# A change to a kernel

A Trainium2 kernel in Tile for eight cores. Each change is traced through the code before it is run; then its result is given, and at the end why.

## The inputs

From the reference program:

~~~python
D_MODEL = 2048
BATCH = 1
SEQ = 512
DEPTH = 1
D_MIX = D_MODEL
SSD_WIDTH = D_MIX // 2
ATT_WIDTH = D_MIX - SSD_WIDTH
SSD_HEAD_DIM = 64
SSD_HEADS = SSD_WIDTH // SSD_HEAD_DIM
SSD_GROUPS = 2
SSD_STATE = 128
SSD_CHUNK = 128
CONV_WIDTH = 4
CONV_CH = SSD_WIDTH + 2 * SSD_GROUPS * SSD_STATE
ATT_HEAD_DIM = 64
ATT_HEADS = ATT_WIDTH // ATT_HEAD_DIM
ATT_KV_HEADS = 4
ATT_GROUP = ATT_HEADS // ATT_KV_HEADS
KV_WIDTH = ATT_KV_HEADS * ATT_HEAD_DIM
CMP_BLOCK = 32
CMP_STRIDE = 16
CMP_HIDDEN = 256
SEL_BLOCK = 64
N_SELECT = 16
WINDOW = 512
Q_BLOCK = 128
N_BRANCH = 3
ROPE_THETA = 500000.0
ROPE_DIM = ATT_HEAD_DIM // 4
D_FF = -((-8 * D_MODEL) // (3 * 256)) * 256
NORM_EPS = 1e-6
NEG_INF = -1e30
FORCE_SCORE = 1e4
IN_WIDTHS = (SSD_WIDTH, CONV_CH, SSD_HEADS, ATT_WIDTH, KV_WIDTH, KV_WIDTH, KV_WIDTH, KV_WIDTH, KV_WIDTH, KV_WIDTH, ATT_HEADS * N_BRANCH)
D_IN = sum(IN_WIDTHS)
kernel_name = 'hymba_ssd_nsa_hybrid_block'
_drawn_inputs = setup_float32
def setup_float32(seed: int = 0) -> dict:
    key = jax.random.key(0)
    k = jax.random.split(key, 24)
    f32 = jnp.float32
    L = DEPTH
    def dense(kk, shape, fan_in):
        return jax.random.normal(kk, shape, f32) * fan_in ** -0.5
    def gain(kk, shape):
        return 1.0 + 0.05 * jax.random.normal(kk, shape, f32)
    dt = jnp.exp(jax.random.uniform(k[5], (L, SSD_HEADS), f32, math.log(1e-3), math.log(1e-1)))
    return {
        'x': jax.random.normal(k[0], (BATCH, SEQ, D_MODEL), f32),
        'attn_norm_w': gain(k[1], (L, D_MODEL)),
        'w_in': dense(k[2], (L, D_MODEL, D_IN), D_MODEL),
        'conv_w': dense(k[3], (L, CONV_WIDTH, CONV_CH), CONV_WIDTH),
        'conv_b': 0.01 * jax.random.normal(k[4], (L, CONV_CH), f32),
        'dt_bias': dt + jnp.log(-jnp.expm1(-dt)),
        'a_log': jnp.log(jax.random.uniform(k[6], (L, SSD_HEADS), f32, 1.0, 16.0)),
        'd_skip': 1.0 + 0.1 * jax.random.normal(k[7], (L, SSD_HEADS), f32),
        'ssd_norm_w': gain(k[8], (L, SSD_WIDTH)),
        'cmp_w1_k': dense(k[9], (L, CMP_BLOCK * ATT_HEAD_DIM, CMP_HIDDEN), CMP_BLOCK * ATT_HEAD_DIM),
        'cmp_w2_k': dense(k[10], (L, CMP_HIDDEN, ATT_HEAD_DIM), CMP_HIDDEN),
        'cmp_w1_v': dense(k[11], (L, CMP_BLOCK * ATT_HEAD_DIM, CMP_HIDDEN), CMP_BLOCK * ATT_HEAD_DIM),
        'cmp_w2_v': dense(k[12], (L, CMP_HIDDEN, ATT_HEAD_DIM), CMP_HIDDEN),
        'cmp_pe_k': 0.1 * jax.random.normal(k[13], (L, CMP_BLOCK, ATT_HEAD_DIM), f32),
        'cmp_pe_v': 0.1 * jax.random.normal(k[14], (L, CMP_BLOCK, ATT_HEAD_DIM), f32),
        'w_out': dense(k[15], (L, D_MIX, D_MODEL), D_MIX),
        'ffn_norm_w': gain(k[16], (L, D_MODEL)),
        'w_gate': dense(k[17], (L, D_MODEL, D_FF), D_MODEL),
        'w_up': dense(k[18], (L, D_MODEL, D_FF), D_MODEL),
        'w_down': dense(k[19], (L, D_FF, D_MODEL), D_FF),
        'final_norm_w': gain(k[20], (D_MODEL,)),
    }
def setup_float32(seed=0):
    import zlib
    import numpy as np
    out = dict(_drawn_inputs(seed))
    spreads = {}
    factors = {'conv_b': 6.661, 'cmp_pe_k': 33.153, 'cmp_pe_v': 3.48}
    for name, (base, spread) in spreads.items():
        noise = np.random.default_rng([zlib.crc32(name.encode()), seed]).standard_normal(out[name].shape)
        drawn = base * np.exp(spread * noise) if base else spread * noise
        out[name] = jnp.asarray(drawn.astype(out[name].dtype))
    for name, factor in factors.items():
        out[name] = (out[name] * factor).astype(out[name].dtype)
    return out
def setup_inputs():
    return {k: jnp.asarray(v).astype(jnp.bfloat16) for k, v in setup_float32(0).items()}
~~~

## The kernel

This version passes the check below. Parts that the changes do not touch are left out, as marked.

~~~python
import numpy as np
import ml_dtypes
from concourse import mybir
import concourse.bass as bass
BF = mybir.dt.bfloat16
F32 = mybir.dt.float32
ACT = mybir.ActivationFunctionType
ALU = mybir.AluOpType
AX = mybir.AxisListType
ALL = [list(range(8))]
EIGHT = ("core_a", "core_b", "hbm")
NEG = -float(2.0 ** 99)
# ... lines 13 to 26 left out
def _consts():
    bf = ml_dtypes.bfloat16
    ident = np.eye(128, dtype=np.float32)
# ... lines 30 to 46 left out
    end = np.arange(31) * 16 + 31
    cm = np.where(end[None, :] <= t[:, None], 0.0, NEG)
    cmq = np.zeros((128, 4, 32), np.float32)
# ... lines 50 to 58 left out
    cb = np.concatenate([a for _, a in packs], axis=1).astype(bf)
    upper = np.where(i[:, None] <= i[None, :], 1.0, 0.0).astype(np.float32)
    valid = (i >= 31).astype(np.float32)[:, None]
    cf = np.concatenate([ident, upper, valid, np.full((128, 4), -0.5, np.float32)], axis=1).astype(np.float32)
    return cb, off, cf, ident.astype(bf)
def kernel(tc, ins, outs):
    nc = tc.nc
    V, S, G, T, SP = nc.vector, nc.scalar, nc.gpsimd, nc.tensor, nc.sync
    E = mybir.EngineType
    cb_np, off, cf_np, id_np = _consts()
    cb_d = nc.inline_tensor(cb_np, name="cbf")
    cf_d = nc.inline_tensor(cf_np, name="cfp")
# ... lines 71 to 80 stand in the diff
        def big(shape, name):
            return pmm.tile(shape, F32, name=name, tag="mm")
        def att(shape, name):
            return pat.tile(shape, F32, name=name, tag="at")
        def med(shape, dt, name):
            return psm.tile(shape, dt, name=name, tag="sm")
        def xch(shape, dt, name):
            return pxc.tile(shape, dt, name=name, tag="xc")
        def run(gen):
            for _ in gen:
                pass
        def weave(*gens):
            live = list(gens)
            while live:
                for x_ in list(live):
                    if next(x_, "end") == "end":
                        live.remove(x_)
        def seq(*gens):
            for x_ in gens:
                yield from x_
        def gate(tile, dep):
            V.tensor_copy(tile, dep)
        def collect(dsts, srcs, pats, key):
            with tc.collective(replica_groups=ALL, shared_outs=list(dsts), sems=len(dsts)) as cc:
                ns = [cc.remote_dma_broadcast_einops(d, s_, remote_sem=sm_, **{key: p_}) for d, s_, p_, sm_ in zip(dsts, srcs, pats, cc.sems)]
                for d, n, sm_ in zip(dsts, ns, cc.sems):
                    cc.wait_inc(sm_, n, acquire=[d])
        def ag(dst, src):
            collect([dst], [src], ["R p f -> S p R f"], "repeat")
        S.preload_act_table_set(EXPSET)
        idt = sb.tile([128, 128], BF, name="idt")
        rowsa = sb.tile([128, 128], BF, name="rowsa")
        V.memset(rowsa[:], 0.0)
        xq = sb.tile([128, 1024], BF, name="xq")
        SP.dma_start(out=xq[:], in_=ins["x"][0][bass.ds((pid // 2) * 128, 128), bass.ds(c2 * 1024, 1024)])
        SP.dma_start(out=idt[:], in_=id_d[:, :])
        SP.dma_start(out=rowsa[0:8, :], in_=ins["attn_norm_w"][0].rearrange("(k p) -> k p", p=128)[bass.ds(c2 * 8, 8), :])
# ... lines 118 to 124 stand in the diff
            c = 0
# ... lines 126 to 132 stand in the diff
        valid = cf[:, 256:257]
        mhalf = cf[:, 257:261]
        ident = idt[:]
        upad = {}
        for nm in "BCX":
            u = arp.tile([128, 515], BF, name="u" + nm, offset=125216 + 3072 + 1056 * "BCX".index(nm))
            V.memset(u[:, 0:3], 0.0)
            upad[nm] = u
        vpad = sb.tile([128, 4, 2, 2, 128], BF, name="vpad")
        vcmp = sb.tile([128, 2, 128], BF, name="vcmp")
        kcmp = sb.tile([128, 2, 31], BF, name="kcmp")
        kpad = sb.tile([128, 2, 2, 512], BF, name="kpad")
        pcz = sb.tile([128, 2, 2, 128], BF, name="pcz")
        prevp = sb.tile([128, 4, 2, 128], BF, name="prevp")
        xdtp = sb.tile([128, 2, 2, 2, 128], BF, name="xdtp")
        hidk = sb.tile([128, 2, 31], BF, name="hidk")
        hidv = sb.tile([128, 2, 128], BF, name="hidv")
        kcvc = sb.tile([128, 512], BF, name="kcvc")
        ksw = sb.tile([128, 512], BF, name="ksw")
        hO = sb.tile([128, 2, 512], F32, name="hO")
# ... lines 153 to 160 left out
        payBb = payB[:].bitcast(BF)
# ... lines 162 to 172 left out
        V.tensor_tensor(out=payA[:], in0=xtp[0][:], in1=anwf[:, 0:4].unsqueeze(2).broadcast_to([128, 4, 128]), op=ALU.mult)
        V.tensor_tensor(out=payBb[:, 0:512].rearrange("p (k t) -> p k t", k=4), in0=xtp[1][:], in1=anwf[:, 4:8].unsqueeze(2).broadcast_to([128, 4, 128]), op=ALU.mult)
        xa = arp.tile([128, 8, 512], BF, name="xa", offset=0)
        xb = arp.tile([128, 8, 257], F32, name="xb", offset=8192)
        collect([xa[:], xb[:]], [payA[:].rearrange("p k t -> p (k t)"), payB[:]], ["R p f -> S p R f"] * 2, "repeat")
        xav = xa[:].rearrange("p (t c) f -> p c t f", c=2)
        xbv = xb[:].bitcast(BF).rearrange("p (t c) f -> p c t f", c=2)
        def xTv(c, kk, ts):
            if kk < 4:
# ... lines 182 to 191 stand in the diff
                           ("cwC", cwv[:, bass.ds(1280 + g * 128, 128)], 4), ("cbC", cbv[:, bass.ds(1280 + g * 128, 128)], 1),
                           ("cwX", cwv[:, bass.ds(pid * 128, 128)], 4), ("cbX", cbv[:, bass.ds(pid * 128, 128)], 1),
                           ("pek", ins["cmp_pe_k"][0].rearrange("(t q) d -> t (q d)", q=2), 16), ("pev", ins["cmp_pe_v"][0].rearrange("(t q) d -> t (q d)", q=2), 16),
                           ("snw", ins["ssd_norm_w"][:, :], 1),
                           ("fnw", ins["ffn_norm_w"][0].rearrange("(k p) -> k p", p=128), 2),
                           ("lnw", ins["final_norm_w"].rearrange("(k p) -> k p", p=128), 2)):
# ... lines 198 to 207 stand in the diff
            return cb[0:rows, o:o + w]
        ones = C("ones")
        dtal = sb.tile([128, 4], BF, name="dtal")
        dskip = sb.tile([128, 1], BF, name="dskip")
        w1 = {}
        w2 = sb.tile([128, 2, 192], BF, name="w2")
        xo = sb.tile([128, 4, 256], BF, name="xo")
# ... lines 215 to 233 stand in the diff
        GOFF = {("g", 0): (80160, 256), ("u", 0): (88352, 256), ("g", 256): (96544, 384), ("u", 256): (108832, 384)}
        def load_gu(lo, dep):
            for n in "gu":
                o_, w_ = GOFF[n, lo]
                t = wgu[n, lo] = arp.tile([128, 16, w_], BF, name=f"w{n}{lo}", offset=o_)
                if n == "g":
                    gate(t[0:1, 0, 0:1], dep)
                for kk in range(2):
                    SP.dma_start(out=t[:, 8 * kk:8 * kk + 8], in_=ins["w_gate" if n == "g" else "w_up"][0].rearrange("(k p) c -> p k c", p=128)[:, 8 * kk:8 * kk + 8, lo:lo + w_])
# ... lines 243 to 246 left out
        def rsqrt(dst, src, n, w):
            tmp = sb.tile([128, w], F32, name="rs_tmp", tag="rs_tmp", bufs=2)
            V.tensor_scalar(out=tmp[:], in0=src, scalar1=1.0 / n, scalar2=EPS, op0=ALU.mult, op1=ALU.add)
            G.tensor_tensor(out=dst, in0=tmp[:], in1=mhalf[:, 0:w], op=ALU.pow)
        def rbcast(r, nt, nm):
            p = xch([128, nt * 128], F32, "rbp" + nm)
            for t in range(nt):
                T.matmul(p[:, t * 128:t * 128 + 128], lhsT=r[:, t:t + 1].broadcast_to([128, 128]), rhs=identf, start=True, stop=True)
            b = sb.tile([128, nt * 128], F32, name="rb" + nm)
            V.tensor_copy(b[:], p[:])
            return b
        def silu(dst, xh, shape, P=128):
            t = sb.tile(shape, BF, name="th", tag=f"th{shape[1]}", bufs=2)
            S.activation(t[0:P], xh, ACT.Tanh)
            V.scalar_tensor_tensor(out=dst, in0=t[0:P], scalar=1.0, in1=xh, op0=ALU.add, op1=ALU.mult)
        def proj(nm, p, ts):
            for i, (c, kk) in enumerate(KO):
                T.matmul(p, lhsT=wt[nm][:, c * 8 + kk, :], rhs=xTv(c, kk, ts), start=i == 0, stop=i == 15)
                if i % 4 == 3:
                    yield
        def flat(p):
            return p[:].rearrange("p t f -> p (t f)")
# ... lines 269 to 301 stand in the diff
        V.tensor_copy(vec[:], vecp[:])
        def vcol(nm):
            return vec[:, ro[nm][0]:ro[nm][0] + ro[nm][1]]
        convw = {c: vcol("cw" + c) for c in "BCX"}
        convb = {c: vcol("cb" + c) for c in "BCX"}
        snw, fnw, lnw = vcol("snw"), vcol("fnw"), vcol("lnw")
        dgs = {}
        for nm in "BCX":
            dg = arp.tile([128, 4, 128], BF, name="dg" + nm, offset=125216 + 1024 * "BCX".index(nm))
# ... lines 311 to 316 stand in the diff
            V.tensor_tensor(out=upad["X"][:, 3:515], in0=flat(p), in1=rb[:], op=ALU.mult)
            yield
        def g_z():
            p = big([128, 4, 128], "pj_z")
            yield from proj("z", p[:], ALLT)
            zh = sb.tile([128, 512], BF, name="zh", tag="xh", bufs=2)
            V.scalar_tensor_tensor(out=zh[:], in0=flat(p), scalar=0.5, in1=rb[:], op0=ALU.mult, op1=ALU.mult)
            yield
            zs = sb.tile([128, 512], BF, name="zs")
            silu(zs[:], zh[:], [128, 512])
            D0["zs"] = zs
# ... lines 328 to 334 stand in the diff
            xh = sb.tile([128, 512], BF, name="xh", tag="xh", bufs=2)
            V.tensor_scalar(out=xh[:], in0=p[:], scalar1=convb[nm][:, 0:1], scalar2=0.5, op0=ALU.add, op1=ALU.mult)
            yield
            c = sb.tile([128, 512], BF, name=f"c{nm}")
            silu(c[:], xh[:], [128, 512])
            D0["c" + nm] = c
            yield
        dt = sb.tile([128, 4, 2], F32, name="dt")
        adt = sb.tile([128, 4, 2], F32, name="adt")
        gates = sb.tile([128, 4, 6], F32, name="gates")
# ... lines 345 to 363 left out
        def g_ssd(hf):
            c0 = 256 * hf
# ... lines 366 to 380 left out
            last = ap[:, :, :, 127].rearrange("p h c -> p c h")
# ... lines 382 to 433 left out
            for c in range(2):
                ci = 2 * hf + c
                sl = slice(c * 128, c * 128 + 128)
                for h in range(2):
                    T.matmul(yp[:, sl], lhsT=xd_[:, c, h, :], rhs=mt[:, h, sl], start=h == 0, stop=ci == 0 and h == 1)
                if ci:
                    for h in range(2):
                        T.matmul(yp[:, sl], lhsT=prevp[:, ci, h, :], rhs=cx[:, h, sl], start=False, stop=h == 1)
# ... lines 442 to 448 stand in the diff
            V.tensor_tensor(out=yz[:], in0=ysk[:], in1=D0["zs"][:, c0:c0 + 256], op=ALU.mult)
            S.activation(payt[:].bitcast(BF)[:, 0:256], yz[:], ACT.Copy, scale=snw[:, 0:1])
            sq = sb.tile([128, 256], BF, name=f"sq{hf}", tag="sq")
            S.activation(sq[:], yz[:], ACT.Square)
            yield
            p = xch([128, 2], F32, f"ysq{hf}")
            for t in range(2):
                T.matmul(p[:, t:t + 1], lhsT=sq[:, t * 128:t * 128 + 128], rhs=ones[:, 0:1], start=True, stop=True)
            V.tensor_copy(payt[:, 256:258], p[:])
            yield
        def rope(keep, p, dsts):
            a = sb.tile([128, 512], BF, name="ra", tag="ra")
            b = sb.tile([128, 512], BF, name="rbb", tag="rbb")
            V.tensor_tensor(out=b[:], in0=keep[:], in1=C("cos"), op=ALU.mult)
            V.tensor_tensor(out=a[:], in0=p[:], in1=C("sin"), op=ALU.mult)
            for lo, hi, dst in dsts:
                V.tensor_tensor(out=dst, in0=a[lo:hi], in1=b[lo:hi], op=ALU.add)
        def g_qrope():
            p = att([128, 512], "rpq")
            T.matmul(p[:], lhsT=C("swap"), rhs=q[:], start=True, stop=True)
# ... lines 469 to 482 stand in the diff
                for par in range(2):
                    for h_ in range(2):
# ... lines 485 to 624 stand in the diff
            H[hf]["mixA"] = arp.tile([128, 8, 258], F32, name=f"mixA{hf}", offset=24608 + 8256 * hf)
            ag(H[hf]["mixA"][:], payt[:])
        def g_wout(hf):
# ... lines 628 to 655 stand in the diff
            H[hf]["pay2t"] = pay2t
            pay2 = pay2t[:].bitcast(BF)
            hsq = sb.tile([128, 2, 256], BF, name=f"hsq{hf}", tag="s1k", bufs=5)
            S.activation(hsq[:], hs, ACT.Square)
            for m in range(2):
                V.tensor_scalar(out=pay2[:, m * 256:m * 256 + 256], in0=hO[:, m, c0:c0 + 256], scalar1=fnw[:, m:m + 1], scalar2=None, op0=ALU.mult)
            yield
            p = xch([128, 2], F32, f"hsp{hf}")
# ... lines 664 to 671 left out
        def g_gu(hf, js):
# ... lines 673 to 676 left out
            for j in js:
                w = 128 if j < 5 else 64
                p = big([128, 2, 256], f"gu{hf}{j}")
                if j < 5:
                    lo = 0 if j < 2 else 256
# ... lines 682 to 708 left out
                aT.append(a)
        out = outs[0][0]
        PCS = [(0, 128), (128, 128), (256, 128), (384, 64), (448, 64)]
        F = {}
        def g_down(pc):
            t0, n = PCS[pc]
            aT = H[t0 // 256]["aT"]
            l0 = t0 % 256
# ... lines 717 to 723 stand in the diff
                        T.matmul(p[:, mi, :], lhsT=wd[:, j, m * 128:m * 128 + 128], rhs=aT[j][:, l0:l0 + n], start=j == 0, stop=j == 5)
                if mg % 2:
                    S.copy(stg[:, mg * mp:mg * mp + mp, :], p[:])
                else:
                    V.tensor_copy(stg[:, mg * mp:mg * mp + mp, :], p[:])
                yield
            rcv = arp.tile([128, 8, 2, n], BF, name=f"rcv{pc}", offset=65824 + 4096 * (pc % 2))
            collect([rcv[:]], [stg[:]], ["R p (S m) t -> S p R m t"], "rearrange")
            F[pc] = rcv
        def g_fin1(pc):
# ... lines 734 to 751 left out
            p2 = xch([128, 1], F32, f"fsp{pc}")
# ... lines 753 to 760 left out
        def g_fin2(pc):
# ... lines 762 to 764 left out
            fs = sb.tile([128, 1], F32, name=f"fs{pc}")
            V.reduce_sum(fs[0:n], fat[0:n, :, 128:129].rearrange("p r t -> p t r"), axis=AX.X)
            tmp = sb.tile([128, 1], F32, name=f"ft{pc}")
            V.tensor_scalar(out=tmp[0:n], in0=fs[0:n], scalar1=1.0 / 2048, scalar2=EPS, op0=ALU.mult, op1=ALU.add)
            rf = sb.tile([128, 1], F32, name=f"rf{pc}")
            G.tensor_tensor(out=rf[0:n], in0=tmp[0:n], in1=mhalf[0:n, 0:1], op=ALU.pow)
            fin = arp.tile([128, 8, 256], BF, name=f"fin{pc}", offset=32928 + 4096 * (pc % 2))
# ... lines 772 to 785 stand in the diff
        mixsend(1)
        run(g_gu(0, range(0, 2)))
        weave(g_gu(0, range(2, 4)), g_wout(1))
        wd = arp.tile([128, 6, 2048], BF, name="wd", offset=0)
        gate(wd[0:1, 0, 0:1], H[1]["pay2t"][:].bitcast(BF)[0:1, 0:1])
        V.memset(wd[64:128, 5, :], 0.0)
        for k in range(5):
            SP.dma_start(out=wd[:, k, :], in_=ins["w_down"][0][k * 128:k * 128 + 128, :])
        SP.dma_start(out=wd[0:64, 5, :], in_=ins["w_down"][0][640:704, :])
# ... lines 795 to 811 left out
~~~

## The check

Each version is built for the chip and then run in the instruction-level simulator with its race detector on. The run must end, and the outputs must be finite and agree with the reference within bounds. A version can fail by a data race, a semaphore race, a deadlock, NaN or inf, wrong values, a read of memory that it has not written, or a refusal by the build. The simulator fills memory that was never written with NaN and refuses most reads of bytes that still belong to an earlier tile. Tile gives a tile its slot at its first write; tiles of one tag take their slots in the order in which the code first writes them, while other ready work may be reordered; a deadlock over slots is found when the kernel is built. The race detector takes semaphore waits and drains, with what follows from them, as order. Queue order serves between TensorE's matmuls and transposes, except in the row-tile case below; on another engine it does not order a compute instruction's write after an earlier compute instruction's read, whatever the distance. It also counts as data races, when nothing orders them, two engines on one PSUM bank and 32-partition quadrant, reads included; two matmuls from different row tiles of one tiling mode into one bank and quadrant; and two Pool instructions in which different Q7 cores both read or both write the same 16 partitions, the cores being counted from each operand's start partition. A wait on an engine's compute instruction covers its earlier compute instructions. Most reads of SBUF or PSUM bytes last written under another tensor's name are refused, padding included.

## Change 1, to the kernel above

~~~diff
--- before.py
+++ after.py
@@ -71,10 +71,10 @@
     id_d = nc.inline_tensor(id_np, name="idp")
     pid = SP.partition_id()
     g, kvh, c2, sel = pid // 4, pid // 2, pid % 2, (pid // 2) % 2
-    pt_, pv, pa = T.partition_id(), V.partition_id(), S.partition_id()
+    pt_, pv = T.partition_id(), V.partition_id()
     with tc.sbuf_pool(name="ar", bufs=1) as arp, tc.sbuf_pool(name="sb", bufs=1) as sb, \
-            tc.psum_pool(name="pmm", bufs=3) as pmm, \
-            tc.psum_pool(name="pat", bufs=2) as pat, \
+            tc.psum_pool(name="pmm", bufs=2) as pmm, \
+            tc.psum_pool(name="pat", bufs=3) as pat, \
             tc.psum_pool(name="psm", bufs=2) as psm, \
             tc.psum_pool(name="pxc", bufs=1) as pxc, \
             tc.manual_schedule(engines={E.PE, E.DVE, E.Activation, E.SP}):
@@ -118,7 +118,7 @@
         cf = sb.tile([128, cf_np.shape[1]], F32, name="cf")
         wv = ins["w_in"][0].rearrange("(k p) c -> p k c", p=128)
         wt = {}
-        WOFF = {"kv": (16416, 128), "q": (20512, 128), "bc": (24608, 128), "X": (28704, 128), "vt": (32800, 72), "z": (35104, 128)}
+        WOFF = {"ksw": (16416, 128), "q": (20512, 128), "bc": (24608, 128), "X": (28704, 128), "tok": (32800, 136), "kcvc": (37152, 128), "z": (41248, 128)}
         for nm, (o_, w_) in WOFF.items():
             wt[nm] = arp.tile([128, 16, w_], BF, name="w_" + nm, offset=o_)
         def wload(nm, parts):
@@ -126,7 +126,7 @@
             for st, n in parts:
                 SP.dma_start(out=wt[nm][:, :, c:c + n], in_=wv[:, :, bass.ds(st, n)])
                 c += n
-        wload("kv", [(3600 + c2 * 512 + kvh * 64, 64), (3856 + c2 * 768 + kvh * 64, 64)])
+        wload("ksw", [(4112 + kvh * 64, 64), (4624 + kvh * 64, 64)])
         SP.dma_start(out=cf[:], in_=cf_d[:, :])
         identf = cf[:, 0:128]
         upper = cf[:, 128:256]
@@ -182,10 +182,8 @@
                 return xav[:, c, ts, kk * 128:kk * 128 + 128]
             return xbv[:, c, ts, (kk - 4) * 128:(kk - 4) * 128 + 128]
         KO = [(c, kk) for kk in range(8) for c in range(2)]
-        gate(wt["vt"][0:1, 0, 0:1], payBb[0:1, 0:1])
-        wload("vt", [(2560 + pid * 2, 2), (5136 + pid * 6, 6), (4368 + c2 * 512 + kvh * 64, 64)])
+        gate(wt["q"][0:1, 0, 0:1], payBb[0:1, 0:1])
         wload("q", [(2576 + pid * 128, 128)])
-        wload("bc", [(2048 + sel * 256 + g * 128, 128)])
         r0, ro = 0, {}
         cwv, cbv = ins["conv_w"][0], ins["conv_b"]
         for nm, src, n in (("cwB", cwv[:, bass.ds(1024 + g * 128, 128)], 4), ("cbB", cbv[:, bass.ds(1024 + g * 128, 128)], 1),
@@ -198,10 +196,8 @@
             SP.dma_start(out=rows[r0:r0 + n, :], in_=src)
             ro[nm] = (r0, n)
             r0 += n
-        kvp = sb.tile([128, 768], BF, name="kvp")
         ubc = sb.tile([128, 256], BF, name="ubc")
-        landKV = arp.tile([128, 8, 768], BF, name="landKV", offset=39200)
-        landBC = arp.tile([128, 8, 256], BF, name="landBC", offset=51488)
+        landBC = arp.tile([128, 8, 256], BF, name="landBC", offset=45344)
         cb = sb.tile([128, cb_np.shape[1]], BF, name="cb")
         def C(n, rows=128):
             o, w = off[n]
@@ -215,19 +211,23 @@
         for i, s_ in enumerate("kv"):
             w1[s_] = arp.tile([128, 16, 256], BF, name="w1" + s_, offset=55584 + 8192 * i)
         wo = arp.tile([128, 16, 256], BF, name="wo", offset=71968)
+        wload("bc", [(2048 + sel * 256 + g * 128, 128)])
+        SP.dma_start(out=cb[:], in_=cb_d[:, :])
+        wload("tok", [(2560 + pid * 2, 2), (5136 + pid * 6, 6), (4368 + kvh * 64, 64), (4880 + kvh * 64, 64)])
+        SP.dma_start(out=dtal[:, 0:2], in_=ins["dt_bias"][0:1, :].broadcast_to([128, 2]))
+        SP.dma_start(out=dtal[:, 2:4], in_=ins["a_log"][0:1, :].broadcast_to([128, 2]))
+        for h in range(2):
+            SP.dma_start(out=dskip[64 * h:64 * h + 64, :], in_=ins["d_skip"][0][bass.ds(pid * 2 + h, 1)].rearrange("(a o) -> a o", o=1).broadcast_to([64, 1]))
+        wload("X", [(1024 + pid * 128, 128)])
         def loads2():
-            gate(cb[0:1, 0:1], kvp[0:1, 0:1])
-            SP.dma_start(out=cb[:], in_=cb_d[:, :])
-            wload("X", [(1024 + pid * 128, 128)])
+            gate(wt["kcvc"][0:1, 0, 0:1], ubc[0:1, 0:1])
+            wload("kcvc", [(3600 + kvh * 64, 64), (3856 + kvh * 64, 64)])
             for i, s_ in enumerate("kv"):
                 SP.dma_start(out=w1[s_][:], in_=ins["cmp_w1_" + s_][0].rearrange("(t d) c -> d t c", d=128))
-            for o_, s_ in ((0, "k"), (64, "k"), (128, "v")):
-                SP.dma_start(out=w2[:, :, o_:o_ + 64], in_=ins["cmp_w2_" + s_][0].rearrange("(m p) d -> p m d", p=128))
-            wload("z", [(pid * 128, 128)])
-            SP.dma_start(out=dtal[:, 0:2], in_=ins["dt_bias"][0:1, :].broadcast_to([128, 2]))
-            SP.dma_start(out=dtal[:, 2:4], in_=ins["a_log"][0:1, :].broadcast_to([128, 2]))
-            for h in range(2):
-                SP.dma_start(out=dskip[64 * h:64 * h + 64, :], in_=ins["d_skip"][0][bass.ds(pid * 2 + h, 1)].rearrange("(a o) -> a o", o=1).broadcast_to([64, 1]))
+                for o_ in ((0, 64) if s_ == "k" else (128,)):
+                    SP.dma_start(out=w2[:, :, o_:o_ + 64], in_=ins["cmp_w2_" + s_][0].rearrange("(m p) d -> p m d", p=128))
+                if s_ == "k":
+                    wload("z", [(pid * 128, 128)])
             SP.dma_start(out=wo[:], in_=ins["w_out"][0].rearrange("(k p) c -> p k c", p=128))
             SP.dma_start(out=xo[:], in_=ins["x"][0].rearrange("(t p) d -> p t d", p=128)[:, :, bass.ds(pid * 256, 256)])
         wgu = {}
@@ -269,33 +269,25 @@
         ALLT = slice(0, 4)
         H = [dict(), dict()]
         D0 = {}
-        pk = big([128, 4, 128], "pj_kv")
-        run(proj("kv", pk[:], ALLT))
+        pk = big([128, 4, 128], "pj_ksw")
+        run(proj("ksw", pk[:], ALLT))
         sst = sb.tile([128, 4], F32, name="sst")
         xs = xb[:].rearrange("p (t c) f -> p t c f", c=2)
         V.tensor_tensor(out=sst[:], in0=xs[:, :, 0, 256], in1=xs[:, :, 1, 256], op=ALU.add)
         rt = sb.tile([128, 4], F32, name="rt")
         rsqrt(rt[:], sst[:], 2048, 4)
         rb = rbcast(rt, 4, "x")
-        V.tensor_tensor(out=kvp[:, 0:512], in0=flat(pk), in1=rb[:], op=ALU.mult)
-        tok = sb.tile([128, 4, 8], F32, name="tok")
-        p = att([128, 4, 72], "tokp")
-        for t in range(4):
-            for i, (c, kk) in enumerate(KO):
-                T.matmul(p[:, t, :], lhsT=xTv(c, kk, t), rhs=wt["vt"][:, c * 8 + kk, :], start=i == 0, stop=i == 15)
-        V.tensor_tensor(out=kvp[:, 512:768].rearrange("p (t d) -> p t d", t=4), in0=p[:, :, 8:72], in1=rt[:].unsqueeze(2).broadcast_to([128, 4, 64]), op=ALU.mult)
-        ag(landKV[:], kvp[:])
-        loads2()
-        V.tensor_tensor(out=tok[:], in0=p[:, :, 0:8], in1=rt[:].unsqueeze(2).broadcast_to([128, 4, 8]), op=ALU.mult)
+        V.tensor_tensor(out=ksw[:], in0=flat(pk), in1=rb[:], op=ALU.mult)
+        q = sb.tile([128, 512], BF, name="q")
+        qr = sb.tile([128, 512], BF, name="qr")
         pq_ = big([128, 4, 128], "pj_q")
         run(proj("q", pq_[:], ALLT))
-        q = sb.tile([128, 512], BF, name="q")
-        qr = sb.tile([128, 512], BF, name="qr")
         V.tensor_tensor(out=q[:], in0=flat(pq_), in1=rb[:], op=ALU.mult)
         pb_ = big([128, 2, 128], "pj_bc")
         run(proj("bc", pb_[:], bass.ds((pt_ % 2) * 2, 2)))
         V.tensor_tensor(out=ubc[:], in0=flat(pb_), in1=rb[:, bass.ds((pv % 2) * 256, 256)], op=ALU.mult)
         ag(landBC[:], ubc[:])
+        loads2()
         vecp = xch([128, 128], BF, "vecp")
         T.transpose(vecp[:], rows[:], ident)
         vec = sb.tile([128, 128], F32, name="vec")
@@ -311,6 +303,21 @@
             for w in range(4):
                 V.tensor_scalar(out=dg[:, w, :], in0=ident, scalar1=convw[nm][:, w:w + 1], scalar2=None, op0=ALU.mult)
             dgs[nm] = dg
+        tok = sb.tile([128, 4, 8], F32, name="tok")
+        def g_tok():
+            for hf in range(2):
+                p = att([128, 2, 136], f"tokp{hf}")
+                for t in range(2):
+                    for i, (c, kk) in enumerate(KO):
+                        T.matmul(p[:, t, :], lhsT=xTv(c, kk, 2 * hf + t), rhs=wt["tok"][:, c * 8 + kk, :], start=i == 0, stop=i == 15)
+                        if i % 8 == 7:
+                            yield
+                ts = slice(2 * hf, 2 * hf + 2)
+                V.tensor_tensor(out=tok[:, ts, :], in0=p[:, :, 0:8], in1=rt[:, ts].unsqueeze(2).broadcast_to([128, 2, 8]), op=ALU.mult)
+                for b in range(2):
+                    V.tensor_tensor(out=vpad[:, ts, b, 0, 0:64], in0=p[:, :, 8 + 64 * b:72 + 64 * b], in1=rt[:, ts].unsqueeze(2).broadcast_to([128, 2, 64]), op=ALU.mult)
+                G.tensor_copy(vpad[:, ts, :, 1, 64:128], vpad[:, ts, :, 0, 0:64])
+            yield
         def g_X():
             p = big([128, 4, 128], "pj_X")
             yield from proj("X", p[:], ALLT)
@@ -328,7 +335,7 @@
         def g_conv(nm):
             if nm != "X":
                 V.tensor_copy(upad[nm][:, 3:515].rearrange("p (a b) -> p a b", a=2), landBC[:, bass.ds((pv // 4) * 4 + (2 if nm == "C" else 0), 2), :])
-            p = big([128, 512], f"cv{nm}")
+            p = xch([128, 512], F32, f"cv{nm}")
             for w in range(4):
                 T.matmul(p[:], lhsT=dgs[nm][:, w, :], rhs=upad[nm][:, w:w + 512], start=w == 0, stop=w == 3)
             yield
@@ -442,7 +449,10 @@
             yield
             ysk = sb.tile([128, 256], F32, name=f"ysk{hf}", tag="ysk")
             V.scalar_tensor_tensor(out=ysk[:], in0=XT, scalar=dskf[:, 0:1], in1=yp[:], op0=ALU.mult, op1=ALU.add)
-            yield
+            H[hf]["ysk"] = ysk
+        def g_pay(hf):
+            c0 = 256 * hf
+            ysk = H[hf]["ysk"]
             payt = sb.tile([128, 258], F32, name=f"pay{hf}", tag="pay", bufs=2)
             H[hf]["payt"] = payt
             yz = sb.tile([128, 256], F32, name=f"yz{hf}", tag="s1k", bufs=5)
@@ -469,14 +479,21 @@
             yield
             rope(q, p, [(0, 128, qr[:])])
             yield
-        def g_kv():
-            dyn = bass.ds((pa // 2) * 2, 1)
-            S.copy(kcvc[:].unsqueeze(1), landKV[:, dyn, 0:512])
-            V.tensor_copy(ksw[:].unsqueeze(1), landKV[:, bass.ds((pv // 2) * 2 + 1, 1), 0:512])
+        def g_krope():
             p = att([128, 512], "rpk")
             T.matmul(p[:], lhsT=C("swap"), rhs=ksw[:], start=True, stop=True)
             yield
-            kps = {}
+            rope(ksw, p, [(0, 64, kpad[0:64, 0, 0, :]), (64, 128, kpad[64:128, 1, 1, :])])
+            S.copy(kpad[64:128, 1, 0, :], kpad[0:64, 0, 0, :])
+            S.copy(kpad[0:64, 0, 1, :], kpad[64:128, 1, 1, :])
+            yield
+        def g_kcvc():
+            p = big([128, 4, 128], "pj_kcvc")
+            yield from proj("kcvc", p[:], ALLT)
+            V.tensor_tensor(out=kcvc[:], in0=flat(p), in1=rb[:], op=ALU.mult)
+            yield
+        kps = {}
+        def g_kp():
             for i, s_ in enumerate("kv"):
                 kp = kps[s_] = sb.tile([128, 16, 32], BF, name=f"kp{s_}")
                 b = 64 * i
@@ -485,140 +502,111 @@
                         src = kcvc[b:b + 64, 16 * h_:16 * h_ + 496].rearrange("p (i t q) -> p q t i", t=8, q=2)[:, par]
                         (V.tensor_copy if par else S.copy)(kp[64 * par:64 * par + 64, 8 * h_:8 * h_ + 8, 0:31], src)
                 V.tensor_copy(kp[:, :, 31], vcol("pe" + s_))
-                if i == 0:
-                    yield
-                    rope(ksw, p, [(0, 64, kpad[0:64, 0, 0, :]), (64, 128, kpad[64:128, 1, 1, :])])
-                    yield
-            S.copy(kpad[64:128, 1, 0, :], kpad[0:64, 0, 0, :])
-            S.copy(kpad[0:64, 0, 1, :], kpad[64:128, 1, 1, :])
+                yield
+        def g_hid(s_):
+            p = xch([128, 2, 32], F32, f"hidp{s_}")
+            for m in range(2):
+                for t in range(16):
+                    T.matmul(p[:, m, :], lhsT=w1[s_][:, t, m * 128:m * 128 + 128], rhs=kps[s_][:, t, :], start=t == 0, stop=t == 15)
+                yield
+            pb = sb.tile([128, 2], F32, name=f"pb{s_}")
+            V.tensor_copy(pb[:], p[:, :, 31])
+            hh = sb.tile([128, 2, 31], BF, name=f"hh{s_}", tag="hh", bufs=2)
+            for m in range(2):
+                V.tensor_scalar(out=hh[:, m, :], in0=p[:, m, 0:31], scalar1=pb[:, m:m + 1], scalar2=0.5, op0=ALU.add, op1=ALU.mult)
+            th = sb.tile([128, 2, 31], BF, name=f"hth{s_}", tag="hth", bufs=2)
+            S.activation(th[:], hh[:], ACT.Tanh)
+            yield
+            V.scalar_tensor_tensor(out=(hidk if s_ == "k" else hidv)[:, :, 0:31], in0=th[:], scalar=1.0, in1=hh[:], op0=ALU.add, op1=ALU.mult)
+            p = xch([128, 64], F32, f"cp{s_}")
+            for m in range(2):
+                if s_ == "k":
+                    T.matmul(p[:, 0:31], lhsT=w2[:, m, 0:128], rhs=hidk[:, m, :], start=m == 0, stop=m == 1)
+                else:
+                    T.matmul(p[:], lhsT=hidv[:, m, :], rhs=w2[:, m, 128:192], start=m == 0, stop=m == 1)
+            yield
             for h in range(2):
-                for b in range(2):
-                    V.tensor_copy(vpad[:, :, b, h, 64 * h:64 * h + 64].unsqueeze(1), landKV[:, bass.ds((pv // 2) * 2 + b, 1), 512:768].rearrange("p o (t d) -> p o t d", t=4))
-            yield
-            hps = {}
-            for i, s_ in enumerate("kv"):
-                p = hps[s_] = med([128, 2, 32], F32, f"hidp{i}")
-                for m in range(2):
-                    for t in range(16):
-                        T.matmul(p[:, m, :], lhsT=w1[s_][:, t, m * 128:m * 128 + 128], rhs=kps[s_][:, t, :], start=t == 0, stop=t == 15)
-                    yield
-            for i, s_ in enumerate("kv"):
-                p = hps[s_]
-                pb = sb.tile([128, 2], F32, name=f"pb{s_}")
-                V.tensor_copy(pb[:], p[:, :, 31])
-                hh = sb.tile([128, 2, 31], BF, name=f"hh{s_}", tag="hh", bufs=2)
-                for m in range(2):
-                    V.tensor_scalar(out=hh[:, m, :], in0=p[:, m, 0:31], scalar1=pb[:, m:m + 1], scalar2=0.5, op0=ALU.add, op1=ALU.mult)
-                th = sb.tile([128, 2, 31], BF, name=f"hth{s_}", tag="hth", bufs=2)
-                S.activation(th[:], hh[:], ACT.Tanh)
-                hps[s_] = (hh, th)
-            yield
-            for i, s_ in enumerate("kv"):
-                hh, th = hps[s_]
-                V.scalar_tensor_tensor(out=(hidk if i == 0 else hidv)[:, :, 0:31], in0=th[:], scalar=1.0, in1=hh[:], op0=ALU.add, op1=ALU.mult)
-            p = med([128, 31], F32, "kcp")
-            for m in range(2):
-                T.matmul(p[:], lhsT=w2[:, m, 0:128], rhs=hidk[:, m, :], start=m == 0, stop=m == 1)
-            p2 = med([128, 64], F32, "vcp")
-            for m in range(2):
-                T.matmul(p2[:], lhsT=hidv[:, m, :], rhs=w2[:, m, 128:192], start=m == 0, stop=m == 1)
-            yield
-            for h in range(2):
-                S.copy(kcmp[64 * h:64 * h + 64, h, :], p[64 * h:64 * h + 64, :])
-            for h in range(2):
-                V.tensor_copy(vcmp[:, h, 64 * h:64 * h + 64], p2[:])
-            yield
-        def at_score(hf, h, b):
+                if s_ == "k":
+                    V.tensor_copy(kcmp[64 * h:64 * h + 64, h, :], p[64 * h:64 * h + 64, 0:31])
+                else:
+                    V.tensor_copy(vcmp[:, h, 64 * h:64 * h + 64], p[:])
+            yield
+        def at_score(hf, h, b, qi):
             c0 = 256 * hf
-            nk = 15 if hf == 0 else 31
-            n0 = nk if b == 0 else (2 * hf + 1) * 128
-            ns = (nk, nk) if b == 0 else (n0, n0 + 128)
             mx = sb.tile([128, 2], F32, name="mx", tag="mx", bufs=4)
-            pss = []
-            if b == 0:
-                ps_ = att([128, 2, 32], f"sc{hf}{h}")
-            elif hf == 0:
-                ps_ = att([128, 384], f"s{hf}{h}{b}")
-            for qi in range(2):
-                n = ns[qi]
-                if b == 0:
-                    p = ps_[:, qi, 0:nk]
-                    T.matmul(p, lhsT=q[:, c0 + qi * 128:c0 + qi * 128 + 128], rhs=kcmp[:, h, 0:nk], start=True, stop=False)
-                    c_ = (2 * hf + qi) * 32
-                    T.matmul(p, lhsT=ident, rhs=C("cmq")[:, c_:c_ + nk], start=False, stop=True)
-                else:
-                    p = ps_[:, 128 * qi:128 * qi + n] if hf == 0 else att([128, n], f"s{hf}{h}{b}{qi}")[:]
-                    T.matmul(p, lhsT=qr[:, c0 + qi * 128:c0 + qi * 128 + 128], rhs=kpad[:, h, b - 1, 0:n], start=True, stop=False)
-                    T.matmul(p[:, n - 128:n], lhsT=ident, rhs=C("mqk"), start=False, stop=True)
-                pss.append(p)
-            yield
-            if b == 0:
-                V.reduce_max(mx[:], ps_[:, :, 0:nk], axis=AX.X)
-            else:
-                for qi in range(2):
-                    V.reduce_max(mx[:, qi:qi + 1], pss[qi], axis=AX.X)
             nm = sb.tile([128, 2], F32, name="nm", tag="nm", bufs=4)
-            V.tensor_scalar(out=nm[:], in0=mx[:], scalar1=-0.125, scalar2=None, op0=ALU.mult)
             sm = sb.tile([128, 2], F32, name="sm", tag="sm", bufs=4)
             if b == 0:
-                P = [pcz[:, h, qi, 0:nk] for qi in range(2)]
-                PT = [pcz[:, h, qi, :] for qi in range(2)]
+                nk = 15 if hf == 0 else 31
+                ps_ = att([128, 2, 32], f"sc{hf}{h}")
+                for a in range(2):
+                    p = ps_[:, a, 0:nk]
+                    T.matmul(p, lhsT=q[:, c0 + a * 128:c0 + a * 128 + 128], rhs=kcmp[:, h, 0:nk], start=True, stop=False)
+                    c_ = (2 * hf + a) * 32
+                    T.matmul(p, lhsT=ident, rhs=C("cmq")[:, c_:c_ + nk], start=False, stop=True)
+                V.reduce_max(mx[:], ps_[:, :, 0:nk], axis=AX.X)
+                V.tensor_scalar(out=nm[:], in0=mx[:], scalar1=-0.125, scalar2=None, op0=ALU.mult)
+                for a in range(2):
+                    S.activation(pcz[:, h, a, 0:nk], ps_[:, a, 0:nk], ACT.Exp, scale=0.125, bias=nm[:, a:a + 1], accum_out=sm[:, a:a + 1])
+                P = (pcz, nk)
             else:
-                pt_ = sb.tile([128, 2, 512], BF, name="pq", tag="pq", bufs=2)
-                P = PT = [pt_[:, qi, 0:ns[qi]] for qi in range(2)]
-            for qi in range(2):
-                S.activation(P[qi], pss[qi], ACT.Exp, scale=0.125, bias=nm[:, qi:qi + 1], accum_out=sm[:, qi:qi + 1])
-            H[hf][h, b] = (P, PT, sm)
-            yield
-        def at_trans(hf, h, b):
-            P, PT, sm = H[hf][h, b]
+                n = (2 * hf + qi + 1) * 128
+                p = att([128, n], f"s{hf}{h}{b}{qi}")
+                T.matmul(p[:], lhsT=qr[:, c0 + qi * 128:c0 + qi * 128 + 128], rhs=kpad[:, h, b - 1, 0:n], start=True, stop=False)
+                T.matmul(p[:, n - 128:n], lhsT=ident, rhs=C("mqk"), start=False, stop=True)
+                V.reduce_max(mx[:, 0:1], p[:], axis=AX.X)
+                V.tensor_scalar(out=nm[:, 0:1], in0=mx[:, 0:1], scalar1=-0.125, scalar2=None, op0=ALU.mult)
+                P = sb.tile([128, 512], BF, name="pq", tag="pq", bufs=4)
+                S.activation(P[:, 0:n], p[:], ACT.Exp, scale=0.125, bias=nm[:, 0:1], accum_out=sm[:, 0:1])
+            H[hf][h, b, qi] = (P, sm)
+        def at_scale(hf, h, b, qi):
+            P, sm = H[hf][h, b, qi]
             co = sb.tile([128, 2], F32, name="co", tag="co", bufs=4)
-            V.reciprocal(co[:], sm[:])
-            V.tensor_tensor(out=co[:], in0=co[:], in1=gates[:, 2 * hf:2 * hf + 2, 3 * h + b], op=ALU.mult)
-            if b == 0 and hf == 0:
-                V.tensor_tensor(out=co[:, 0:1], in0=co[:, 0:1], in1=valid, op=ALU.mult)
-            for qi in range(2):
-                V.tensor_scalar(out=P[qi], in0=P[qi], scalar1=co[:, qi:qi + 1], scalar2=None, op0=ALU.mult)
-            nb = 1 if b == 0 else 2 * hf + 2
-            tp = med([128, nb, 256], BF, f"tp{hf}{h}{b}")
-            for qi in range(2):
-                for ki in range(1 if b == 0 else 2 * hf + qi + 1):
-                    T.transpose(tp[:, ki, qi * 128:qi * 128 + 128], PT[qi][:, ki * 128:ki * 128 + 128], ident)
-            yield
-            pT = sb.tile([128, 4, 256], BF, name="pT", tag="pT", bufs=2)
-            if nb == 1:
-                V.tensor_copy(pT[:, 0], tp[:, 0])
+            if b == 0:
+                V.reciprocal(co[:], sm[:])
+                V.tensor_tensor(out=co[:], in0=co[:], in1=gates[:, 2 * hf:2 * hf + 2, 3 * h], op=ALU.mult)
+                if hf == 0:
+                    V.tensor_tensor(out=co[:, 0:1], in0=co[:, 0:1], in1=valid, op=ALU.mult)
+                nk = P[1]
+                V.tensor_tensor(out=pcz[:, h, :, 0:nk], in0=pcz[:, h, :, 0:nk], in1=co[:].unsqueeze(2).broadcast_to([128, 2, nk]), op=ALU.mult)
             else:
-                S.copy(pT[:, 0:nb - 1], tp[:, 0:nb - 1])
-                V.tensor_copy(pT[:, nb - 1, 128:256], tp[:, nb - 1, 128:256])
-            H[hf][h, b] = (pT, nb)
-            yield
-        def at_value(hf, h, b):
-            if (h, b) == (0, 0):
+                n = (2 * hf + qi + 1) * 128
+                V.reciprocal(co[:, 0:1], sm[:, 0:1])
+                V.tensor_scalar(out=P[:, 0:n], in0=P[:, 0:n], scalar1=co[:, 0:1], scalar2=gates[:, 2 * hf + qi, 3 * h + b:3 * h + b + 1], op0=ALU.mult, op1=ALU.mult)
+        def at_trans(hf, h, b, qi):
+            P, sm = H[hf][h, b, qi]
+            nb = 2 if b == 0 else 2 * hf + qi + 1
+            tp = med([128, nb, 128], BF, f"tp{hf}{h}{b}{qi}")
+            for a in range(nb):
+                T.transpose(tp[:, a, :], pcz[:, h, a, :] if b == 0 else P[:, a * 128:a * 128 + 128], ident)
+            pT = sb.tile([128, 4, 128], BF, name="pT", tag="pT", bufs=4)
+            S.copy(pT[:, 0:nb], tp[:])
+            H[hf][h, b, qi] = (pT, nb)
+        def at_value(hf, h, b, qi, first, last):
+            if first:
                 H[hf]["oT"] = big([128, 256], f"oT{hf}")
             oT = H[hf]["oT"]
-            pT, nb = H[hf][h, b]
+            pT, nb = H[hf][h, b, qi]
             for ki in range(nb):
-                q0 = 128 if b and ki == nb - 1 else 0
-                lhs = vcmp[:, h, :] if b == 0 else vpad[:, ki, b - 1, h, :]
-                T.matmul(oT[:, q0:256], lhsT=lhs, rhs=pT[:, ki, q0:256], start=h == 0 and b == 0, stop=h == 1 and b == 2 and ki == nb - 1, skip_group_check=True)
-            yield
-        UN = [(h, b) for h in range(2) for b in range(3)]
-        def g_att(hf):
-            for i in range(8):
-                gs = []
-                if i < 6:
-                    gs.append(at_score(hf, *UN[i]))
-                if 1 <= i < 7:
-                    gs.append(at_trans(hf, *UN[i - 1]))
-                if i >= 2:
-                    gs.append(at_value(hf, *UN[i - 2]))
-                live = gs[::-1]
-                while live:
-                    for x_ in list(live):
-                        if next(x_, "end") == "end":
-                            live.remove(x_)
-                    yield
+                if b == 0:
+                    T.matmul(oT[:, ki * 128:ki * 128 + 128], lhsT=vcmp[:, h, :], rhs=pT[:, ki, :], start=False, stop=last and ki == nb - 1, skip_group_check=True)
+                else:
+                    T.matmul(oT[:, qi * 128:qi * 128 + 128], lhsT=vpad[:, ki, b - 1, h, :], rhs=pT[:, ki, :], start=first and ki == 0, stop=False, skip_group_check=True)
+        UN = [(h, b, qi) for h in range(2) for b in (1, 2) for qi in range(2)] + [(0, 0, 0), (1, 0, 0)]
+        def g_att(hf, lo=0, hi=10, hook=None):
+            n = hi - lo
+            for i in range(n + 4):
+                if i < n:
+                    at_score(hf, *UN[lo + i])
+                if 1 <= i < n + 1:
+                    at_scale(hf, *UN[lo + i - 1])
+                if 2 <= i < n + 2:
+                    at_trans(hf, *UN[lo + i - 2])
+                if i >= 4:
+                    if hook and lo + i - 4 == 8:
+                        yield from hook
+                    at_value(hf, *UN[lo + i - 4], lo + i - 4 == 0, lo + i - 4 == 9)
+                yield
         def mixsend(hf):
             payt = H[hf]["payt"]
             V.tensor_copy(payt[:].bitcast(BF)[:, 256:512], H[hf]["oT"][:])
@@ -628,28 +616,28 @@
             c0 = hf * 256
             mixAt = H[hf]["mixA"]
             mixA = mixAt[:].bitcast(BF)
+            ys = sb.tile([128, 2], F32, name=f"ys{hf}")
+            V.reduce_sum(ys[:], mixAt[:, :, 256:258].rearrange("p r t -> p t r"), axis=AX.X)
+            ry = sb.tile([128, 2], F32, name=f"ry{hf}")
+            rsqrt(ry[:], ys[:], 1024, 2)
             p1 = big([128, 2, 256], f"hp1{hf}")
             for m in range(2):
                 for k in range(8):
                     T.matmul(p1[:, m, :], lhsT=wo[:, k, m * 128:m * 128 + 128], rhs=mixA[:, k, 0:256], start=k == 0, stop=k == 7)
                     if k % 4 == 3:
                         yield
-            ys = sb.tile([128, 2], F32, name=f"ys{hf}")
-            V.reduce_sum(ys[:], mixAt[:, :, 256:258].rearrange("p r t -> p t r"), axis=AX.X)
-            ry = sb.tile([128, 2], F32, name=f"ry{hf}")
-            rsqrt(ry[:], ys[:], 1024, 2)
+            rby = rbcast(ry, 2, f"y{hf}")
+            hs = hO[:, :, c0:c0 + 256]
+            V.tensor_tensor(out=hs, in0=p1[:], in1=rby[:].unsqueeze(1).broadcast_to([128, 2, 256]), op=ALU.mult)
+            yield
             p2 = big([128, 2, 256], f"hp2{hf}")
             for m in range(2):
+                for t in range(2):
+                    T.matmul(p2[:, m, t * 128:t * 128 + 128], lhsT=xo[:, 2 * hf + t, m * 128:m * 128 + 128], rhs=ident, start=m == 0 and t == 0, stop=False, skip_group_check=True)
                 for k in range(8):
-                    T.matmul(p2[:, m, :], lhsT=wo[:, 8 + k, m * 128:m * 128 + 128], rhs=mixA[:, k, 256:512], start=k == 0, stop=False)
+                    T.matmul(p2[:, m, :], lhsT=wo[:, 8 + k, m * 128:m * 128 + 128], rhs=mixA[:, k, 256:512], start=False, stop=k == 7, skip_group_check=True)
                     if k % 4 == 3:
                         yield
-                for t in range(2):
-                    T.matmul(p2[:, m, t * 128:t * 128 + 128], lhsT=xo[:, 2 * hf + t, m * 128:m * 128 + 128], rhs=ident, start=False, stop=t == 1)
-            rby = rbcast(ry, 2, f"y{hf}")
-            yield
-            hs = hO[:, :, c0:c0 + 256]
-            V.tensor_tensor(out=hs, in0=p1[:], in1=rby[:].unsqueeze(1).broadcast_to([128, 2, 256]), op=ALU.mult)
             V.tensor_tensor(out=hs, in0=p2[:], in1=hs, op=ALU.add)
             yield
             pay2t = sb.tile([128, 258], F32, name=f"payh{hf}", tag="pay", bufs=2)
@@ -717,7 +705,7 @@
             stg = arp.tile([128, 16, n], BF, name=f"stg{pc}", offset=57632 + 4096 * (pc % 2))
             mp = 512 // n
             for mg in range(16 // mp):
-                p = big([128, mp, n], f"dn{pc}_{mg}")
+                p = (att if mg % 2 else big)([128, mp, n], f"dn{pc}_{mg}")
                 for mi in range(mp):
                     m = mg * mp + mi
                     for j in range(6):
@@ -772,14 +760,19 @@
             V.tensor_scalar(out=fin[0:n], in0=fa[0:n, :, 0:256], scalar1=rf[0:n, 0:1], scalar2=None, op0=ALU.mult)
             SP.dma_start(out=out[t0:t0 + n, :], in_=fin[0:n].rearrange("p r f -> p (r f)"))
             yield
-        weave(g_X(), seq(g_qrope(), g_kv()))
+        weave(g_tok(), seq(g_krope(), g_qrope()))
         dtg()
-        weave(g_z(), seq(g_conv("B"), g_conv("C"), g_conv("X")))
-        weave(g_ssd(0), g_att(0))
+        a0 = g_att(0, 0, 8)
+        weave(g_X(), (next(a0) for _ in range(6)))
+        weave(seq(g_conv("B"), g_conv("C"), g_conv("X")), a0)
+        weave(g_kcvc(), g_ssd(0))
+        weave(g_kp(), g_hid("k"))
+        weave(g_z(), seq(g_hid("v"), g_att(0, 8, 10)))
+        run(g_pay(0))
         mixsend(0)
         load_gu(0, H[0]["payt"][:].bitcast(BF)[0:1, 256:257])
         a1 = g_att(1)
-        weave(g_ssd(1), (next(a1) for _ in range(8)))
+        weave(seq(g_ssd(1), g_pay(1)), (next(a1) for _ in range(8)))
         weave(a1, g_wout(0))
         load_gu(256, H[0]["pay2t"][:].bitcast(BF)[0:1, 0:1])
         load_gu5()
~~~

### Trace

1. The hunks in order.
 - `pa` is dropped. `pmm` goes from 3 to 2 and `pat` from 2 to 3.
 - `WOFF` gets `ksw`, `tok` (136 wide) and `kcvc`. The first load is `ksw`.
 - Loads are reordered, `kvp` and `landKV` go, and `landBC` moves to 45344.
 - `loads2` is gated on `ubc`.
 - The key/value projections become local, with no gather. `g_tok` fills `tok` and `vpad`.
 - `g_conv` moves its PSUM tile from tag `mm` to tag `xc`.
 - `g_ssd` is split and `g_pay` takes its tail.
 - `g_krope`, `g_kcvc`, `g_kp` and `g_hid` replace `g_kv`.
 - Attention units become (h, b, qi), with the compressed branch last.
 - `g_wout` reorders its two PSUM tiles and opens `p2` with the residual.
 - `g_down` alternates tags `at` and `mm`. The top-level schedule is rewoven.

2. PSUM space: the old pools hold 3+2+2+1 = 8 banks and the new ones 2+3+2+1 = 8. The largest changed tiles are `[128, 512]` F32, which is 2048 bytes, or one bank. `tokp` is 2·136·4 = 1088 bytes. A four-block `tp` is 4·128·2 = 1024 bytes. It fits.

3. Arena bytes: a 128-wide weight is 16·128·2 = 4096 and `tok` is 16·136·2 = 4352. So `ksw` is 16416–20512, `q` to 24608, `bc` to 28704, `X` to 32800, `tok` to 37152, `kcvc` to 41248, `z` to 45344. `landBC` is 8·256·2 = 4096, to 49440, below `w1` at 55584. `xb` ends at 8192 + 8·257·4 = 16416. Nothing here overlaps. `mixA0` (24608–32864) covers `bc`, `X` and 64 bytes of `tok`, all last read before `mixsend(0)`. `mixA1` (32864–41120) covers `tok` and `kcvc`, read long before. Closed.

4. Are the columns right? Cumulative widths are z 0, conv 1024, dt 2560, q 2576, then 3600, 3856, 4112, 4368, 4624, 4880, and gates 5136. The old `3600 + c2*512` with `3856 + c2*768` gives (3600, 3856) for even cores and (4112, 4624) for odd ones. The new code loads both pairs on each core with `kvh * 64`, the same contents. Old values were 4368 and 4880; `tok` holds these at columns 8–71 and 72–135, matching `8 + 64 * b:72 + 64 * b`. Correct.

5. `vpad`: V writes `[:, ts, b, 0, 0:64]`, and `G.tensor_copy(vpad[:, ts, :, 1, 64:128], vpad[:, ts, :, 0, 0:64])` copies SBUF to SBUF. GpSimd touches no PSUM, so the operand is legal. All operands start at partition 0, so each Q7 core keeps its own 16 partitions. The halves differ, and Tile tracks the V-to-G dependency. The zeroing of the other halves is in lines left out, and the old code needed the same zeros.

6. Does `loads2` leave a tile unwritten? `cb`, `dtal`, `dskip` and `X` are loaded before any `C(...)` use. `w2` receives columns 0 and 64 for `k` and 128 for `v`. `z` is loaded after `k`. `wo` and `xo` remain. `kcvc` is gated by `ubc`, written by V just earlier. All have a writer.

7. Slots of tag `mm` with two buffers, which is the main deadlock question. `pj_ksw`, `pj_q` and `pj_bc` each finish with a V read before the next but one. `weave(g_X(), (next(a0) for _ in range(6)))` runs i=0..5. At i=4 `oT0` is first written while `pj_X` may be open: two slots, no third. `oT0` then lives to `mixsend(0)`, leaving one slot. Convolutions use `xch`, one tile at a time. `pj_kcvc` takes the free slot and V reads it at the fifth step. `pj_z` then takes it.

8. The woven `g_ssd(0)` might need an `mm` slot while `pj_kcvc` is unfinished. Its PSUM allocations are among the lines left out, so this is not settled. The printed `yp` comes at the generator's end, where `oT` plus `yp` is at most two.

9. `weave(a1, g_wout(0))`: `oT1` holds one slot. `p1` takes the other, and its only read, `in0=p1[:]`, now precedes the first write of `p2`. The old order read `p1` after `p2` and needed three. In `weave(g_gu(0, range(2, 4)), g_wout(1))`, `oT1` is already read by `mixsend(1)`, so one `gu` tile and one `hp` tile fit, so far as the printed lines show.

10. Tag `xc` with one buffer: `cvB`, `cvC` and `cvX` are sequential and attention takes none. `hidpk` is read by `pb` and `hh` before `cpk` is written, and `cpk` is copied to `kcmp` before `hidpv`. `g_z` takes none. `rbpy0` is copied inside `rbcast`. No cycle.

11. Attention trips for `g_att(0, 0, 8)`: n=8 and i runs 0..11. i=0 scores unit 0. i=1 scales it. i=2 transposes it. i=4 evaluates it with `first` true. At i=11 unit 7 is evaluated. `sm` (4 buffers) lives one step. `pq` (4) lives two steps. `pT` (4) is written at i and read at i+2. The three `at` banks are read in the same step by V and ScalarE. The six advances leave six more steps, so `next(a0)` never runs out. `a1` has 14 steps, of which 8 are taken early.

12. `g_att(0, 8, 10)`: i=0..5 evaluates units 8 and 9 with `last` at 9. It follows `g_hid("v")`, so `kcmp` and `vcmp` are written. `kps["k"]` is stored at `g_kp`'s first step, before `g_hid("k")` first runs. For b=0, `P` is `(pcz, nk)` and `at_scale` takes `P[1]`. `at_trans` uses `pcz[:, h, a, :]`, as the old `PT` did.

13. Written bits of `oT`: the only `start=True` is unit 0, ki=0, on columns 0:128 of all quadrants. The Trainium skill's PSUM page says this clears the bits of the whole 2 KiB bank, and that a later matmul without the flag overwrites clear columns. Unit 1 writes columns 128:256, finding clear bits, so it overwrites and then adds. Units 8 and 9 add with `start=False`. Unit 0 always precedes them in TensorE order. The groups use disjoint columns on full partitions. Correct.

14. `p2` follows the same rule: m=0, t=0 has `start=True`; the other three residual blocks overwrite clear columns, and all later `wo` products add. Between m=0 and m=1 no second start occurs. The sum equals the old one.

15. Scaling: b≥1 uses `scalar1=co[:, 0:1]` and `scalar2=gates[...]`, both F32, as the Trainium skill's rule that two pointer scalars share a dtype asks. Gates index `3 * h + b` is unchanged. `valid` still multiplies the first block only. Column 1 of `mx`, `nm` and `sm` is unwritten for b≥1 and also unread.

16. `ysk` (tag with one buffer) is written by `g_ssd(0)` and read in `g_pay(0)`, before `g_ssd(1)` writes it. `D0["zs"]` is set by `g_z`, before `run(g_pay(0))`. In `g_down`, even `mg` uses `big` and odd uses `att`, each read at once by V or ScalarE.

17. Weighing: no fault follows from the printed lines. The riskiest new access is unit 1's `start=False` write to `oT`, closed by unit 0's `start=first and ki == 0` clearing the bank. The remaining exposure is a slot cycle in unseen `g_ssd` lines, or unseen uses of dropped names. The forecast is a pass.

Verdict before the run: it passes the check (chance of passing: 75 in 100).

### Result

The version passed the check.

## Why change 1 passed

A near version deadlocked:

~~~text
concourse.bass_interp.DeadlockException: Deadlock detected!
Tile hp20_1260 (needed by I-1261, InstMatmult from kernel.py::632) is waiting for a slot of tag 'mm' of pool 'pmm' (bufs=2); all of that tag's slots are held by hp10_1187, oT1_1062.
If the tiles on a line above must be live at the same time, raise bufs= for their tag or give some of them another tag.
Core 0, ins I-1262, InstMatmult from kernel.py::632 deadlocked waiting for instruction I-1261, InstMatmult from kernel.py::632 to start in instruction I-1262
Core 0, ins I-1263, InstMatmult from kernel.py::632 deadlocked waiting for instruction I-1262, InstMatmult from kernel.py::632 to start in instruction I-1263
[cut]
~~~

From that version to this one:

~~~diff
--- before.py
+++ after.py
@@ -617,4 +617,8 @@
             mixAt = H[hf]["mixA"]
             mixA = mixAt[:].bitcast(BF)
+            ys = sb.tile([128, 2], F32, name=f"ys{hf}")
+            V.reduce_sum(ys[:], mixAt[:, :, 256:258].rearrange("p r t -> p t r"), axis=AX.X)
+            ry = sb.tile([128, 2], F32, name=f"ry{hf}")
+            rsqrt(ry[:], ys[:], 1024, 2)
             p1 = big([128, 2, 256], f"hp1{hf}")
             for m in range(2):
@@ -623,20 +627,16 @@
                     if k % 4 == 3:
                         yield
-            ys = sb.tile([128, 2], F32, name=f"ys{hf}")
-            V.reduce_sum(ys[:], mixAt[:, :, 256:258].rearrange("p r t -> p t r"), axis=AX.X)
-            ry = sb.tile([128, 2], F32, name=f"ry{hf}")
-            rsqrt(ry[:], ys[:], 1024, 2)
+            rby = rbcast(ry, 2, f"y{hf}")
+            hs = hO[:, :, c0:c0 + 256]
+            V.tensor_tensor(out=hs, in0=p1[:], in1=rby[:].unsqueeze(1).broadcast_to([128, 2, 256]), op=ALU.mult)
+            yield
             p2 = big([128, 2, 256], f"hp2{hf}")
             for m in range(2):
+                for t in range(2):
+                    T.matmul(p2[:, m, t * 128:t * 128 + 128], lhsT=xo[:, 2 * hf + t, m * 128:m * 128 + 128], rhs=ident, start=m == 0 and t == 0, stop=False, skip_group_check=True)
                 for k in range(8):
-                    T.matmul(p2[:, m, :], lhsT=wo[:, 8 + k, m * 128:m * 128 + 128], rhs=mixA[:, k, 256:512], start=k == 0, stop=False)
+                    T.matmul(p2[:, m, :], lhsT=wo[:, 8 + k, m * 128:m * 128 + 128], rhs=mixA[:, k, 256:512], start=False, stop=k == 7, skip_group_check=True)
                     if k % 4 == 3:
                         yield
-                for t in range(2):
-                    T.matmul(p2[:, m, t * 128:t * 128 + 128], lhsT=xo[:, 2 * hf + t, m * 128:m * 128 + 128], rhs=ident, start=False, stop=t == 1)
-            rby = rbcast(ry, 2, f"y{hf}")
-            yield
-            hs = hO[:, :, c0:c0 + 256]
-            V.tensor_tensor(out=hs, in0=p1[:], in1=rby[:].unsqueeze(1).broadcast_to([128, 2, 256]), op=ALU.mult)
             V.tensor_tensor(out=hs, in0=p2[:], in1=hs, op=ALU.add)
             yield
~~~

The easiest place to break was the slot count of tag `mm`, cut by the change to `bufs=2`. In `weave(a1, g_wout(0))`, `oT1` holds one slot until `mixsend(1)` copies it, and that call comes only after the weave ends. One slot is left for both `hp10` and `hp20`.

In the passing version `p1` is written, `rbcast(ry, 2, f"y{hf}")` follows, and `V.tensor_tensor(out=hs, in0=p1[:], ...)` reads `p1` for the last time before the first matmul into `p2`. The slot is then free.

The near version's code puts the matmuls into `p2` first and the read of `p1` after them. Its message says so: `hp20_1260` waits for a slot of `mm`, "all of that tag's slots are held by hp10_1187, oT1_1062". The read that would release `hp10` came after the `p2` matmuls, and `oT1` is released only after the weave. The message gives the rule: tiles live together need that many slots. The kernel before the change had the same order, but `bufs=3` protected it.

The new start flags also hold: `start=m == 0 and t == 0` clears the bank's written-bits once, and every later first write to a clear column overwrites (the Trainium skill, PSUM).

On a chip. No chip run of this version is shown, and a pass in the simulator leaves that open.

The trace in hindsight. The forecast was right. Step 9 decided it, naming the old order's need of three slots. Step 2's sizes are right, and step 11's "`sm` (4 buffers) lives one step" holds. Step 10's "`g_z` takes none" holds and matters, because `g_z` is woven with `g_hid("v")`, which uses the one slot of `xc`. In step 7 "V reads it at the fifth step" holds: four yields, then the read. Steps 5 and 8 rested on left-out lines (the zeroing of `vpad`, the PSUM tiles of `g_ssd`); the pass settles both for the simulator.

To carry over. When a PSUM tag's `bufs` is cut, list the tiles live at each weave, the long-lived accumulator included, and check that each tile's last read precedes the first write of the tile that needs its slot.
